# A change to a kernel

A Trainium2 kernel in Tile. Each change is traced through the code before it is run; then its result is given, and at the end why.

## The inputs

From the reference program:

~~~python
D_MODEL = 2048
BATCH = 1
SEQ = 512
DEPTH = 2
N_MIXERS = 2
N_RET_LAYERS = (DEPTH + 1) // 2
N_MLA_LAYERS = DEPTH // 2
EPS = 1e-6
ROPE_BASE = 10000.0
BLOCK = 128
RET_HEADS = 8
RET_DK = D_MODEL // RET_HEADS
RET_DV = 2 * RET_DK
RET_WIDTH = RET_HEADS * RET_DV
RET_QK = RET_HEADS * RET_DK
RET_IN = 2 * RET_QK + 2 * RET_WIDTH
MLA_HEADS = 16
MLA_NOPE = 128
MLA_ROPE = 64
MLA_V = 128
MLA_Q_RANK = 512
MLA_KV_RANK = 512
MLA_WIDTH = MLA_HEADS * MLA_V
MLA_IN = MLA_Q_RANK + MLA_KV_RANK + MLA_ROPE + MLA_WIDTH
kernel_name = "hybrid_retention_mla_adaln"
_drawn_inputs = setup_inputs
def setup_inputs(seed: int = 0) -> dict:
    key = jax.random.key(seed)
    ks = jax.random.split(key, 18)
    def w(k, shape, fan_in, gain=1.0):
        return jax.random.normal(k, shape, jnp.float32) * (gain * fan_in ** -0.5)
    def gain(k, shape):
        return 1.0 + 0.05 * jax.random.normal(k, shape, jnp.float32)
    x = jax.random.normal(ks[0], (BATCH, SEQ, D_MODEL), jnp.float32)
    c = jax.random.normal(ks[1], (BATCH, D_MODEL), jnp.float32)
    start = jax.random.randint(ks[2], (BATCH, 1), 0, 1024, dtype=jnp.int32)
    positions = start + jnp.arange(SEQ, dtype=jnp.int32)[None, :]
    return {
        "x": x,
        "c": c,
        "positions": positions,
        "ada_w": w(ks[3], (DEPTH, D_MODEL, 3 * D_MODEL), D_MODEL, 0.5),
        "ada_b": 0.01 * jax.random.normal(ks[4], (DEPTH, 3 * D_MODEL), jnp.float32),
        "norm_g": gain(ks[5], (DEPTH, D_MODEL)),
        "ret_w_in": w(ks[6], (N_RET_LAYERS, D_MODEL, RET_IN), D_MODEL),
        "ret_gn_g": gain(ks[7], (N_RET_LAYERS, RET_WIDTH)),
        "ret_w_out": w(ks[8], (N_RET_LAYERS, RET_WIDTH, D_MODEL), RET_WIDTH),
        "mla_w_in": w(ks[9], (N_MLA_LAYERS, D_MODEL, MLA_IN), D_MODEL),
        "mla_q_norm_g": gain(ks[10], (N_MLA_LAYERS, MLA_Q_RANK)),
        "mla_w_uq": w(ks[11], (N_MLA_LAYERS, MLA_Q_RANK, MLA_HEADS * (MLA_NOPE + MLA_ROPE)), MLA_Q_RANK),
        "mla_kv_norm_g": gain(ks[12], (N_MLA_LAYERS, MLA_KV_RANK)),
        "mla_w_ukv": w(ks[13], (N_MLA_LAYERS, MLA_KV_RANK, MLA_HEADS * (MLA_NOPE + MLA_V)), MLA_KV_RANK),
        "mla_w_out": w(ks[14], (N_MLA_LAYERS, MLA_WIDTH, D_MODEL), MLA_WIDTH),
        "final_norm_g": gain(ks[15], (D_MODEL,)),
    }
def setup_inputs(seed=0):
    import zlib
    import numpy as np
    out = dict(_drawn_inputs(seed))
    spreads = {}
    factors = {'ada_b': 5.757,
     'norm_g': 2.897,
     'ret_gn_g': 5.685,
     'mla_q_norm_g': 8.0,
     'mla_kv_norm_g': 8.0}
    for name, (base, spread) in spreads.items():
        noise = np.random.default_rng([zlib.crc32(name.encode()), seed]).standard_normal(out[name].shape)
        drawn = base * np.exp(spread * noise) if base else spread * noise
        out[name] = jnp.asarray(drawn.astype(out[name].dtype))
    for name, factor in factors.items():
        out[name] = (out[name] * factor).astype(out[name].dtype)
    return out
~~~

## The kernel

This version passes the check below. Parts that the changes do not touch are left out, as marked.

~~~python
import math
from contextlib import ExitStack, contextmanager
import concourse.bass as bass
import concourse.tile as tile
from concourse import mybir
from concourse.masks import make_causal_mask, make_identity
from concourse._compat import with_exitstack
F32 = mybir.dt.float32
F32R = mybir.dt.float32r
I32 = mybir.dt.int32
AF = mybir.ActivationFunctionType
ALU = mybir.AluOpType
AX = mybir.AxisListType
P = 128
T = 512
NT = T // P
D = 2048
KD = D // P
EPS = 1e-6
RH = 8
# ... lines 21 to 25 left out
def shape_constants():
# ... lines 27 to 32 left out
    gamma = 1.0 - np.exp2(-5.0 - np.arange(RH, dtype=np.float64))
# ... lines 34 to 58 left out
    out,
):
    nc = tc.nc
    PE, ACT, DVE, POOL = nc.tensor, nc.scalar, nc.vector, nc.gpsimd
    x, out = x[0], out[0]
    w_ret_in, w_ret_out = ret_w_in[0], ret_w_out[0]
    w_mla_in, w_uq, w_ukv, w_mla_out = mla_w_in[0], mla_w_uq[0], mla_w_ukv[0], mla_w_out[0]
    base = ctx.enter_context(tc.tile_pool(name="base", bufs=1))
    psum = ctx.enter_context(tc.tile_pool(name="psum", bufs=4, space=bass.MemoryType.PSUM))
    dram = ctx.enter_context(tc.tile_pool(name="dram", bufs=1, space=bass.MemoryType.DRAM))
# ... lines 69 to 75 stand in the diff
    gate_d = dram.tile([2, D], F32, name="gate_d")
    def big(name, dt=F32R):
        return base.tile([P, 2, T], dt, tag="big", bufs=16, name=name)
    def k4(name, dt=F32R):
        return base.tile([P, 2, T], dt, tag="k4", bufs=8, name=name)
    def k4b(name, dt=F32R):
        return base.tile([P, 2, T], dt, tag="k4b", bufs=4, name=name)
    def tmp(name, shape=(P, T)):
        return base.tile(list(shape), F32, tag="tmp", bufs=6, name=name)
    def acc(name):
        return psum.tile([P, T], F32, tag="acc", bufs=4, name=name)
    def aux(name):
        return psum.tile([P, T], F32, tag="aux", bufs=4, name=name)
    def small(name, n=1):
        return base.tile([P, n], F32, tag="small", bufs=24, name=name)
# ... lines 91 to 99 left out
    def rsqrt(src, n, mul, name):
        v = small(f"{name}_v", n)
        DVE.tensor_scalar(out=v, in0=src, scalar1=mul, scalar2=EPS, op0=ALU.mult, op1=ALU.add)
        r = small(f"{name}_r", n)
        POOL.tensor_tensor(out=r, in0=v, in1=mhalf[:, :n], op=ALU.pow)
        return r
    def split(src, hi, lo):
        ACT.copy(hi, src)
        DVE.tensor_sub(lo, src, hi.bitcast(F32))
    def load_w(parts, a, b, name, later=None, where=None):
        raw = base.tile([P, a, b], F32, tag="raw", bufs=3, name=f"{name}_raw")
        for dst, src in parts:
            nc.sync.dma_start(dst(raw), src)
        where = where or (("whi", 3), ("wlo", 3))
        hi, lo = (
            base.tile([P, a, b], F32R, tag=tag, bufs=n, name=f"{name}_{p}") for p, (tag, n) in zip(("hi", "lo"), where)
        )
        if later is None:
            split(raw, hi, lo)
        else:
            later.append(lambda: split(raw, hi, lo))
        return hi, lo
    def rows(w, u, n, c0, cn):
        return w[u * n * P : (u + 1) * n * P, c0 : c0 + cn].rearrange("(k p) n -> p k n", p=P)
    def whole(raw):
        return raw
# ... lines 126 to 129 left out
    def chunk(units, banks, lhs, rhs, evac, tail=1, order=None, seeded=False):
        nu, nb = len(units), len(banks)
# ... lines 132 to 134 left out
        for ui, (load, kts) in enumerate(units[: nu - tail]):
            w = load()
            steps = [(ki, b) for ki in range(len(kts)) for b in order]
            if ui == 0:
                steps = [(ki, b) for b in order for ki in range(len(kts))]
            for ki, b in steps:
                emit(w, kts, ki, b, ui == 0 and ki == 0, False)
            yield
        ws = [(load(), kts) for load, kts in units[nu - tail :]]
# ... lines 144 to 149 left out
    def run(gen, n=None, each=None):
        i = 0
        while n is None or i < n:
            if each is not None:
                each(i)
            if next(gen, StopIteration) is StopIteration:
# ... lines 156 to 169 left out
    vrows = tmp("vrows", (P, 2, P))
    DVE.memset(vrows[:, 1, :], 0.0)
    for r0, n, which, src in (
# ... lines 173 to 179 left out
    ):
        POOL.dma_start(vrows[r0 : r0 + n, which, :], src.rearrange("(r p) -> r p", p=P))
# ... lines 182 to 188 left out
    def modulate(i, ps_shift, ps_scale, k0, n):
        if ps_shift is not None:
            DVE.tensor_add(b_col[i][:, k0 : k0 + n], ps_shift, bias_c[i][:, k0 : k0 + n])
        if ps_scale is not None:
            s = small(f"mod{i}_{k0}", n)
            DVE.tensor_add(s, ps_scale, bias_c[i][:, KD + k0 : KD + k0 + n])
            return DVE.scalar_tensor_tensor(
                out=a_col[i][:, k0 : k0 + n], in0=s, scalar=1.0,
                in1=norm_c[i][:, k0 : k0 + n], op0=ALU.add, op1=ALU.mult,
            )
    def columns(ps, name):
        mc = small(name, 4)
        junk = tmp(f"{name}_d")
        for b in range(4):
            DVE.scalar_tensor_tensor(
                out=junk[:, b * P : (b + 1) * P], in0=ps[:, b * P : (b + 1) * P], scalar=1.0, in1=ident,
                op0=ALU.mult, op1=ALU.mult, accum_out=mc[:, b : b + 1],
            )
        return mc
    def make_h(i, kt, src, dst):
        sc, bi = a_col[i][:, kt : kt + 1], b_col[i][:, kt : kt + 1]
        ACT.activation(dst[:, 0, :], src, AF.Identity, bias=bi, scale=sc)
        hf = tmp(f"h{i}_{kt}f")
        ACT.activation(hf, src, AF.Identity, bias=bi, scale=sc)
# ... lines 213 to 215 left out
    def rotary_tables(cos, sin, col, signed, name, queue):
        pos_i = base.tile([P, T], I32, tag="tmp", bufs=6, name=f"{name}_pi")
# ... lines 218 to 220 left out
        DVE.tensor_scalar(out=r, in0=r, scalar1=rt[:, col : col + 1], scalar2=None, op0=ALU.mult)
        magic = 1.5 * 2.0**23
        DVE.tensor_scalar(out=k, in0=r, scalar1=1.0 / (2 * math.pi), scalar2=magic, op0=ALU.mult, op1=ALU.add)
        DVE.tensor_scalar(out=k, in0=k, scalar1=-magic, scalar2=None, op0=ALU.add)
        yield
        DVE.tensor_scalar(out=kh, in0=k, scalar1=magic * 2048, scalar2=None, op0=ALU.add)
        DVE.tensor_scalar(out=kh, in0=kh, scalar1=-magic * 2048, scalar2=None, op0=ALU.add)
        DVE.tensor_sub(k, k, kh)
        yield
        rest, step = 2 * math.pi, 2.0**-9
        for _ in range(4):
            part = math.floor(rest / step) * step
            rest -= part
            step *= 2.0**-12
            for q in (kh, k):
                DVE.scalar_tensor_tensor(out=r, in0=q, scalar=-part, in1=r, op0=ALU.mult, op1=ALU.add)
            yield
        lim = 3.1415925
        DVE.tensor_scalar(out=r, in0=r, scalar1=lim, scalar2=-lim, op0=ALU.min, op1=ALU.max)
        DVE.scalar_tensor_tensor(out=k, in0=r, scalar=-1.0, in1=r, op0=ALU.mult, op1=ALU.max)
        yield
        ACT.activation(sin, r, AF.Sin)
        ACT.activation(cos, k, AF.Sin, bias=rt[:, 3:4], scale=-1.0)
        if signed:
            DVE.tensor_scalar(out=sin, in0=sin, scalar1=rt[:, 2:3], scalar2=None, op0=ALU.mult)
# ... lines 246 to 258 left out
    def qk_parts(h, u):
        return [
            (lambda raw: raw[:, :, 0:256], rows(w_ret_in, u, 2, h * 256, 256)),
            (lambda raw: raw[:, :, 256:512], rows(w_ret_in, u, 2, 2048 + h * 256, 256)),
# ... lines 263 to 274 left out
    def first_load(kind, u):
        cn = 384 if kind == "g" else 512
        tags = (("k4b", 4), ("k4b", 4)) if kind == "g" else (("whi", 3), ("wlo", 3))
        raw = base.tile([P, 2, cn], F32, tag="raw", bufs=3, name=f"{kind}0_{u}_raw")
        c0 = {"v": 4096, "g": 8192}.get(kind)
        for dst, src in qk_parts(0, u) if kind == "qk" else [(whole, rows(w_ret_in, u, 2, c0, cn))]:
            nc.sync.dma_start(dst(raw), src)
        def prepare():
            hl = [base.tile([P, 2, cn], F32R, tag=t, bufs=n, name=f"{kind}0_{u}_{t}{i}") for i, (t, n) in enumerate(tags)]
            split(raw, *hl)
            loaded[kind, u] = hl
        return prepare
# ... lines 287 to 292 left out
    def add_row(am, aw, k, first):
        ck = cact[:, k : k + 1]
        if first:
            ACT.activation(am, aw[:, k % 2], AF.Identity, scale=ck)
        else:
            DVE.scalar_tensor_tensor(out=am, in0=aw[:, k % 2], scalar=ck, in1=am, op0=ALU.mult, op1=ALU.add)
    def sum_columns(u, am, rest=()):
        ps = aux(f"mc_{u}")
# ... lines 301 to 309 left out
    def swap(old, new):
        if old is not None:
            partial[old] = []
            for b, ps in enumerate(banks[old]):
                keep = l0p.tile([P, T], F32, tag="part", bufs=5, name=f"part_{old}_{len(loaded)}_{b}")
                ACT.copy(keep, ps)
                partial[old].append(keep)
        banks[new] = [acc(f"{new}0_{len(loaded)}_{b}") for b in range(4)]
        for b, keep in enumerate(partial.pop(new, ())):
            ACT.copy(banks[new][b], keep)
# ... lines 320 to 333 left out
    def behind(*engines):
        with ExitStack() as stack:
            for e in engines:
                ins = next((i for i in reversed(nc.cur_bb.bb.instructions) if i.engine == e), None)
                if ins is not None:
# ... lines 339 to 343 left out
    xs = [[big(f"x_{t}_{j}", F32) for j in range(2)] for t in range(NT)]
# ... lines 345 to 350 left out
    for i in range(NU):
        first_aw.append(queued(load_shift_scale, 0, i))
# ... lines 353 to 355 left out
    def square(t):
        ACT.activation(k4b(f"x_sq_{t}_0", F32), xs[t][0], AF.Square, accum_out=ss[t][:, 0:1])
        DVE.scalar_tensor_tensor(
            out=k4b(f"x_sq_{t}_1", F32), in0=xs[t][1], scalar=1.0, in1=xs[t][1], op0=ALU.mult, op1=ALU.mult,
# ... lines 360 to 364 left out
    def normalise(t):
        ACT.activation(xs[t][0], xs[t][0], AF.Identity, scale=norm[t])
        DVE.tensor_scalar(out=xs[t][1], in0=xs[t][1], scalar1=norm[t], scalar2=None, op0=ALU.mult)
    tables_d = dram.tile([2 * P, T], F32, name="tables_d")
# ... lines 369 to 382 left out
    def transpose(kt):
        ps = aux(f"xT_ps_{kt}")
# ... lines 385 to 390 left out
        return lambda: ACT.copy(xT[kt // 2][:, kt % 2, :], ps)
# ... lines 392 to 402 left out
    def make_first(u, mc):
# ... lines 404 to 411 left out
        for kt in (2 * u, 2 * u + 1):
            hT[kt] = big(f"hT_{kt}")
# ... lines 414 to 418 left out
    for u in range(NU):
# ... lines 420 to 459 left out
        else:
            for b, ps in enumerate(banks["v"]):
                st = tmp(f"v0_st{b}")
                queued(ACT.copy, st, ps)
                POOL.dma_start(v_d[b * P : (b + 1) * P, :], st)
# ... lines 465 to 467 left out
            for n, t in enumerate(ret_tables):
                POOL.dma_start(tables_d[n * P : (n + 1) * P, :], t)
# ... lines 470 to 477 left out
    def keep_rows(ps, dst_d, r0, name, func=AF.Identity, own=None):
        st = lpp.tile([P, T], F32, tag="st", bufs=2, name=name) if own is None else own(name)
        ACT.activation(st, ps, func)
        POOL.dma_start(dst_d[r0 : r0 + P, :], st)
# ... lines 482 to 490 left out
    def form_sums(u):
        e, o = (tmp(f"h_{2 * u + i}_f") for i in range(2))
# ... lines 493 to 499 left out
        for i in range(2):
            s = sums_tile(2 * u + i)
            split(f[:, 2 * i : 2 * i + 2, :], s[:, :, 0, :], s[:, :, 1, :])
            sums[2 * u + i] = s
    def form(n, u, b):
# ... lines 505 to 511 left out
    class Step:
        def __init__(self, load=None, prepare=None, multiply=None, follow=None, rows=0, sums=None, banks_free=False):
            self.units = [(load, prepare)] if load else []
            self.multiply, self.follow = multiply, follow or (lambda: None)
            self.rows, self.sums, self.banks_free = rows, sums, banks_free
            self.beside = {"load": [], "form": [], "multiply": []}
    def plain_steps(nu, kn, parts, cn, name, take, n, lhs, rhs, evac, **kw):
        banks = {}
        def step(u):
            w = {}
            def load():
                w["raw"] = base.tile([P, kn, cn], F32, tag="raw", bufs=3, name=f"{name}_{u}_r")
                for dst, src in parts(u):
                    nc.sync.dma_start(dst(w["raw"]), src)
            def prepare():
                w["hl"] = [
                    base.tile([P, kn, cn], F32R, tag=tag, bufs=3, name=f"{name}_{u}_{tag[1]}") for tag in ("whi", "wlo")
                ]
                split(w["raw"], *w["hl"])
            def multiply():
# ... lines 532 to 537 left out
                for ki, b in order:
                    last = u == nu - 1 and ki == kn - 1
                    mm3(banks[b], lhs(w["hl"], ki, u * kn + ki, b), rhs(w["hl"], ki, u * kn + ki, b), u + ki == 0, last)
# ... lines 541 to 544 left out
            return Step(load, prepare, multiply, follow, **{k: v(u) for k, v in kw.items()})
        return [step(u) for u in range(nu)]
# ... lines 547 to 549 left out
    def raw_tile(shape, name):
        turn[0] += 1
        if turn[0] % 2:
            return base.tile(shape, F32, tag="raw", bufs=3, name=f"{name}_r")
# ... lines 554 to 558 left out
    def seven_steps(h):
        x_, s_, y_, z_, m1, m4, m5 = ([None] * 2 for _ in range(7))
        def block(kt, j):
            return wvg[kt * P : (kt + 1) * P, j, h * T : (h + 1) * T]
        def product(banks, n, u, w, first):
            for b in range(2):
                a = form(n, u, b)
# ... lines 566 to 568 left out
        def put_by(ps, name):
            m = tmp(name)
            ACT.copy(m, ps)
            return m
        def step(second, u):
            n = f"vg{h}_{int(second)}{u}"
            w = {}
            def load():
                e_shape = [P, T] if second else [P, 2, T]
                if second:
                    w["o"], w["e"] = raw_tile([P, 2, T], f"{n}o"), raw_tile(e_shape, f"{n}e")
                    nc.sync.dma_start(w["o"], block(2 * u + 1, slice(0, 2)))
                    nc.sync.dma_start(w["e"], block(2 * u, 1))
                else:
                    w["e"], w["o"] = raw_tile(e_shape, f"{n}e"), raw_tile([P, 2, T], f"{n}o")
                    nc.sync.dma_start(w["e"], block(2 * u, slice(0, 2)))
                    nc.sync.dma_start(w["o"], block(2 * u + 1, slice(0, 2)))
            def prepare():
                e, o = w["e"], w["o"]
                if not second:
                    eh, el = part_tiles([P, 2, T], f"{n}e")
                    DVE.tensor_sub(e[:, 1, :], e[:, 1, :], e[:, 0, :])
                    ACT.copy(eh, e)
                    DVE.tensor_sub(o[:, 1, :], o[:, 1, :], e[:, 1, :])
                    DVE.tensor_sub(o[:, 0, :], o[:, 0, :], o[:, 1, :])
                    DVE.tensor_sub(el, e, eh.bitcast(F32))
                    oh, ol = part_tiles([P, 2, T], f"{n}o")
                    ACT.copy(oh, o)
                    DVE.tensor_sub(ol, o, oh.bitcast(F32))
                    w["b11"], w["t1"] = halves((eh, el), 2)
                    w["t4"], w["t2"] = halves((oh, ol), 2)
                else:
                    oh, ol = part_tiles([P, 2, T], f"{n}o")
                    ACT.copy(oh, o)
                    DVE.tensor_sub(e, o[:, 1, :], e)
                    DVE.tensor_sub(ol, o, oh.bitcast(F32))
                    eh, el = part_tiles([P, T], f"{n}e")
                    ACT.copy(eh, e)
                    DVE.tensor_sub(el, e, eh.bitcast(F32))
                    w["b21"], w["b22"] = halves((oh, ol), 2)
                    w["t3"] = (eh, el)
            def multiply():
# ... lines 611 to 623 left out
            def follow():
# ... lines 625 to 633 left out
                if second and u == KD // 2 - 1:
                    for b in range(2):
                        keep_rows(x_[b], v_d, h * T + b * P, f"v{h}_st{b}")
                    for b in range(2):
                        keep_rows(s_[b], g_d, h * T + b * P, f"g{h}_st{b}", AF.Silu, tmp)
                    for b in range(2):
                        r0 = h * T + (2 + b) * P
                        DVE.tensor_add(m4[b], m4[b], y_[b])
                        POOL.dma_start(v_d[r0 : r0 + P, :], m4[b])
                        DVE.tensor_add(m5[b], m5[b], y_[b])
                        ACT.activation(m5[b], m5[b], AF.Silu)
                        POOL.dma_start(g_d[r0 : r0 + P, :], m5[b])
            return Step(load, prepare, multiply, follow, rows=int(second and (u % 2 == 1 or (h > 5 and u > 0))))
        return [step(second, u) for second in (False, True) for u in range(KD // 2)]
    def qk_parts_of(h):
        return lambda u: qk_parts(h, u)
    def in_turn(i):
        return None if i % 2 else tmp
    steps = plain_steps(
# ... lines 653 to 656 left out
    for h in range(1, RH):
        if h < 6:
            steps += plain_steps(
                8, 2, qk_parts_of(h), 512, f"qk{h}", acc, 4,
                lambda w, ki, kt, b: w_block(w, ki, b), lambda w, ki, kt, b: act_row(hT[kt]),
                lambda b, ps, h=h: keep_rows(ps, qk_d, (4 * h + b) * P, f"qk{h}_st{b}", own=in_turn(b)),
# ... lines 663 to 666 left out
        steps += seven_steps(h)
    ripe, summed, clock = [], [], [0]
    def later_modulation(pool, pieces, tags=("bm", "bw")):
        for i, sect, part in pieces:
# ... lines 671 to 673 left out
            for k in range(KD):
# ... lines 675 to 678 left out
                def add(aw=aw, am=am, k=k, what=(name, i, sect, part, am)):
                    ck = cact[:, k : k + 1]
                    if k == 0:
                        DVE.tensor_scalar(out=am, in0=aw, scalar1=ck, scalar2=None, op0=ALU.mult)
                    else:
                        DVE.scalar_tensor_tensor(out=am, in0=aw, scalar=ck, in1=am, op0=ALU.mult, op1=ALU.add)
                    if k == KD - 1:
                        ripe.append((clock[0], what))
                yield add
    def sum_modulation(age=2):
        while ripe and clock[0] - ripe[0][0] >= age:
            name, i, sect, part, am = ripe.pop(0)[1]
            if sect < 2:
# ... lines 692 to 696 left out
                summed.append((name, i, sect, part, None, ps))
                continue
            for j in range(2):
# ... lines 700 to 702 left out
                brow = tmp(f"{name}_brow{j}")
                POOL.dma_start(brow[0:1, :], ada_b[i : i + 1, sect * D + n0 : sect * D + n0 + 512])
                summed.append((name, i, sect, n0, brow, ps))
    def use_modulation():
        while summed:
            name, i, sect, part, brow, ps = summed.pop(0)
            if sect < 2:
                mc = ps[:, 0:8]
                modulate(i, mc if sect == 0 else None, mc if sect == 1 else None, part * 8, 8)
                continue
            row = tmp(f"{name}_row{part}")
            DVE.tensor_add(row[0:1, :], ps[0:1, :], brow[0:1, :])
            POOL.dma_start(gate_d[i : i + 1, part : part + 512], row[0:1, :])
    pools = {}
    def l1_tile(tag, bufs, name, shape=(P, T), dt=F32):
        return pools["l1"].tile(list(shape), dt, tag=tag, bufs=bufs, name=name)
    def odd(name):
# ... lines 720 to 726 stand in the diff
        DVE.tensor_mul(t1, b1, sin if second else cos)
        DVE.tensor_mul(t2, b2, cos if second else sin)
        (DVE.tensor_add if second else DVE.tensor_sub)(t1, t1, t2)
        split(t1, dst[:, 0, :], dst[:, 1, :])
    def retention(h, own, own2=None):
        raws, sg, qk, v, s_hl, aside, ys, yn = {}, [], [], [], [], {}, [], []
        def fetch(key, tag, src_d, r0):
            raws[key] = l1_tile(tag, 4, f"{key}_{h}_r")
            nc.sync.dma_start(raws[key], src_d[r0 : r0 + P, :])
        def load_qk(n):
            for j in range(2):
                fetch(f"qk{n}{j}", "ld", qk_d, (4 * h + 2 * n + j) * P)
        def load_decay():
            aside["dec"] = l1_tile("dec", 1, f"dec_{h}")
            nc.sync.dma_start(aside["dec"], decay[h])
        def load_v():
            for t in range(NT):
                fetch(f"v{t}", "yn", v_d, h * T + t * P)
        def load_gates():
            for j in range(4):
                sg.append(l1_tile("sg", 5, f"sg_{h}_{j}"))
                nc.sync.dma_start(sg[j], g_d[h * T + j * P : h * T + (j + 1) * P, :])
        def rope(n, j):
            dst = (own2 or own)(f"qk_{h}_{n}_{j}p")
            rope_half(raws[f"qk{n}0"], raws[f"qk{n}1"], j == 1, dst, f"rope_{h}_{n}_{j}")
            qk.append(dst)
        def scores():
            aside["s"] = []
            for m in range(NT):
                n = T - m * P
                ps = aux(f"s_{h}_{m}")
# ... lines 758 to 760 left out
                aside["s"].append(ps)
        def decay_scores():
            for m, ps in enumerate(aside["s"]):
                n = T - m * P
                st = tmp(f"s_{h}_{m}f")
                DVE.tensor_mul(st[:, :n], ps[:, :n], aside["dec"][:, :n])
                if m < 3:
                    dst = k4b(f"sT_{h}_{m}")
                    s_hl.append((dst[:, 0, :n], dst[:, 1, :n]))
                    if m == 1:
                        spare = dst
                else:
                    s_hl.append((spare[:, 0, 384:512], spare[:, 1, 384:512]))
                split(st[:, :n], *s_hl[m])
        def split_v():
            for t in range(NT):
                v.append(own(f"v_{h}_{t}"))
                split(raws[f"v{t}"], v[t][:, 0, :], v[t][:, 1, :])
        def values():
            for i in range(NT):
# ... lines 781 to 784 left out
                ys.append(ps)
        def group_norm():
            stats = small(f"bn_{h}", 2 * NT)
            for i in range(NT):
                st = l1_tile("st6", 4, f"st_{h}_{i}", (P, 6))
# ... lines 790 to 795 left out
            DVE.scalar_tensor_tensor(
                out=nmr, in0=stats.rearrange("p (i s) -> p i s", s=2)[:, :, 0], scalar=-1.0, in1=r,
                op0=ALU.mult, op1=ALU.mult,
            )
            for i in range(NT):
                y = l1_tile("yn", 4, f"yn_{h}_{i}")
                ACT.activation(y, ys[i], AF.Identity, bias=nmr[:, i : i + 1], scale=r[:, i : i + 1])
                yn.append(y)
        def gate():
            if h > 0:
                for y, g in zip(yn, sg):
                    DVE.tensor_mul(y, y, g)
        def transposes():
            aside["yT"] = []
            for j in range(4):
                ps = aux(f"yT_{h}_{j}")
# ... lines 812 to 841 stand in the diff
            for kind, fn in piece.items():
                block[first + i].beside[kind].append(fn)
# ... lines 844 to 850 stand in the diff
        block += plain_steps(
            8, 2, qk_parts_of(h), 512, f"qk{h}", acc, 4,
            lambda w, ki, kt, b: w_block(w, ki, b), lambda w, ki, kt, b: act_row(hT[kt]),
            lambda b, ps, h=h: keep_rows(
                ps, qk_d, (4 * h + b) * P, f"qk{h}_st{b}",
                own=tmp if h == 6 else lambda name: l1_tile("yn", 4, name),
            ),
        )
    n_p = len(steps)
    light(block, ())
    steps += block
    heads = [retention(0, k4), retention(1, k4, odd)]
    x1 = []
    ss1 = [small(f"x1_ss{t}", 4) for t in range(NT)]
    NU1 = 4
    def x1_block(t, r):
        if not x1:
            x1.extend([k4(f"x1_{t_}_{j}", F32) for j in range(2)] for t_ in range(NT))
        return x1[t][r // 2][:, r % 2, :]
    o1_banks = {}
    def seed(n, r, t):
        o1_banks[n, r, t] = (aux if n == 3 and r in (1, 2) else acc)(f"o1_{n}_{r}_{t}")
        if n > 0:
# ... lines 874 to 880 stand in the diff
    def load_gate(r):
        o1_gates[r] = l1_tile("sg", 5, f"o1_gate{r}")
        nc.sync.dma_start(o1_gates[r], gate_d[0][r * T : (r + 1) * T].partition_broadcast(P))
    def x1_out(r, t):
        g, v = tmp(f"o1_g{r}_{t}"), x1_block(t, r)
        DVE.tensor_mul(g, o1_banks[3, r, t], o1_gates[r])
        DVE.tensor_add(v, g, o1_res[t, r])
# ... lines 888 to 903 stand in the diff
            w.append(base.tile([P, kn, cn], F32, tag="raw", bufs=3, name=f"o1_{n}_{r}_{u}_r"))
            nc.sync.dma_start(w[0], rows(w_ret_out[2 * n * T : 2 * (n + 1) * T], u, kn, r * T, cn))
        def prepare():
            hl = [base.tile([P, kn, cn], F32R, tag=t, bufs=b, name=f"o1_{n}_{r}_{u}_{t}{i}") for i, (t, b) in enumerate(where)]
            split(w[0], *hl)
            w[:] = hl
        return w, (load, prepare)
    def o1_product(n, w, kt, ki, t, r, cols=slice(0, T), last=False):
        hi, lo = o1_in[n, kt // 2]
        a = tuple(p[:, kt % 2, t * P : (t + 1) * P] for p in (hi, lo))
# ... lines 914 to 919 left out
    def round_steps(n, r, done):
        res = []
        for u in range(NU1):
            w, unit = o1_unit(n, r, u, 2, T)
            step = Step()
            step.units = [unit]
            def multiply(u=u, w=w):
# ... lines 927 to 937 left out
            step.multiply, step.follow = multiply, follow
            res.append(step)
        return res
    def go_on(n, r, after):
        def done(t):
            if after is None:
                o1_banks[n + 1, r, t] = o1_banks[n, r, t]
                return
            keep_sums(n, r, t)
            seed(n, after, t)
        return done
    for n in range(3):
        block = []
        cols = range(4) if n % 2 == 0 else range(3, -1, -1)
# ... lines 952 to 958 stand in the diff
    order = [(r, t) for r in range(2) for t in range(NT)]
    for u in range(4):
        step = Step()
        step.units = [[wide[0]], [wide[1]], [wide[2], wide[4]], [wide[3], wide[5]]][u]
        step.units = [unit for _, unit in step.units]
        step.multiply = lambda u=u: [
            o1_product(3, wide[u][0], u, 0, t, r, slice(r * T, (r + 1) * T)) for r, t in order
        ]
        block.append(step)
    for t in range(NT):
        step = Step()
        step.units = [wide[u][1] for u in (6, 7)] if t == 0 else []
        step.multiply = lambda t=t: [one_token(t, r) for r in range(2)]
        step.follow = lambda t=t: (x1_out(0, t), x1_out(1, t), x1_token(t))
        block.append(step)
    def one_token(t, r):
        if (t, r) == (3, 1):
            queued(h2_pair, 0, 0, 8)
        for u in range(4, 8):
            o1_product(3, wide[u][0], u, 0, t, r, slice(r * T, (r + 1) * T), u == 7)
    def write_whole(t):
        some = o1_in[3, 0][0]
        o1_banks[3, 2, t] = aux(f"o1_3_2_{t}")
        PE.matmul(o1_banks[3, 2, t], some[:, 0, 0:P], some[:, 0, :], start=True, stop=True)
    for t in range(NT):
        block[2].beside["multiply"].append(lambda t=t: write_whole(t))
        block[3].beside["form"].append(lambda t=t: ACT.copy(o1_banks[3, 2, t], x1_block(t, 2)))
        block[5].beside["form"].append(lambda t=t: seed(3, 0, t))
        block[0].beside["load"].append(lambda t=t: load_residual(3, t, "yn"))
        block[2].beside["load"].append(lambda t=t: load_residual(2, t, "ld"))
        block[5].beside["load"].append(lambda t=t: load_residual(0, t, "yn"))
        block[9].beside["load"].append(lambda t=t: load_residual(1, t, "ld"))
    for r, i in ((3, 0), (2, 2), (0, 5), (1, 6)):
        block[i].beside["load"].append(lambda r=r: load_gate(r))
    block[1].banks_free = True
# ... lines 994 to 1009 stand in the diff
            ps = aux(f"x1T_{tp}_{kt}")
            for ki in range(2):
                for t in (2 * tp, 2 * tp + 1):
                    k_ = kt + ki
                    o = ki * 256 + (t % 2) * P
                    PE.transpose(
                        ps[:, o : o + P],
                        x1[t][k_ // 8][:, (k_ % 8) // 4, (k_ % 4) * P : (k_ % 4 + 1) * P],
                        ident,
                    )
            for ki in range(2):
                k_ = kt + ki
                if h2[k_] is None:
                    h2[k_] = big(f"h2_{k_}")
                sc, bi = a_col[1][:, k_ : k_ + 1], b_col[1][:, k_ : k_ + 1]
                src = ps[:, ki * 256 : (ki + 1) * 256]
                hi, lo = (h2[k_][:, a, tp * 256 : (tp + 1) * 256] for a in range(2))
                hf = tmp(f"h2f_{tp}_{k_}")[:, :256]
                ACT.activation(hi, src, AF.Identity, bias=bi, scale=sc)
                if ki == 0:
                    ACT.activation(hf, src, AF.Identity, bias=bi, scale=sc)
                else:
                    DVE.tensor_scalar(out=hf, in0=src, scalar1=sc, scalar2=bi, op0=ALU.mult, op1=ALU.add)
                DVE.tensor_sub(lo, hf, hi.bitcast(F32))
    def x1_token(t):
        s1 = small(f"x1_s1_{t}")
        DVE.tensor_reduce(out=s1, in_=ss1[t], axis=AX.X, op=ALU.add)
        r = rsqrt(s1, 1, 1.0 / D, f"x1_{t}")
        ACT.activation(x1[t][0], x1[t][0], AF.Identity, scale=r)
        DVE.tensor_scalar(out=x1[t][1], in0=x1[t][1], scalar1=r, scalar2=None, op0=ALU.mult)
        if t == 3:
            h2_pair(0, 8, KD)
            h2_pair(1, 0, KD)
    def all_rows():
        yield from later_modulation(lpp, [(i, s_, n) for i, s_ in ((0, 2), (1, 0)) for n in range(2)])
        while "l1" not in pools:
# ... lines 1046 to 1059 stand in the diff
    n_loaded = 3
    n_prepared = prepare_for(0)
    for b in range(4):
        queued(keep_rows, qk0[b], qk_d, b * P, f"qk0_st{b}", AF.Identity, in_turn(b))
    for b in range(3):
        queued(keep_rows, g0[b], g_d, b * P, f"g0_st{b}", AF.Silu, tmp)
    for i, step in enumerate(steps):
        clock[0] = i
        if i == n_p:
            lp.__exit__(None, None, None)
            l1 = tc.tile_pool(name="l1", bufs=1)
            pools["l1"] = l1.__enter__()
            with behind(S_):
                for n, name in enumerate(("cos", "sin")):
                    rotary.append(rot(pools["l1"], name))
                    nc.sync.dma_start(rotary[n], tables_d[n * P : (n + 1) * P, :])
        with behind(S_):
            while n_loaded < min(n_prepared + 3, len(loads)):
                loads[n_loaded]()
                n_loaded += 1
            for load in step.beside["load"]:
                load()
        n_prepared += prepare_for(i + 1)
        with behind(V_, A_):
            use_modulation()
            for form_ in step.beside["form"]:
                form_()
        with behind(T_):
            if step.banks_free:
                sum_modulation()
        with behind(T_):
            step.multiply()
        with behind(T_):
            for multiply in step.beside["multiply"]:
                multiply()
        with behind(V_, A_):
# ... lines 1096 to 1098 left out
            if step.sums is not None:
                form_sums(step.sums)
        if i + 1 < len(steps):
            for _ in range(steps[i + 1].rows):
                with behind(S_):
                    fetched += [f for f in (next(later, None),) if f is not None]
        with behind(V_, A_, T_):
            step.follow()
    assert next(later, None) is None and not fetched and not ripe and not summed
    l1.__exit__(None, None, None)
    def out_projection(
        tile_, src_d, w, gate, res, name, keep, stage_out, first_hooks, after_token, once=False, seeded=False, final=True
    ):
# ... lines 1112 to 1114 left out
        def lhs(w_, ki, kt, t):
            hi, lo = w_[1]
            return hi[:, kt % 2, t * P : (t + 1) * P], lo[:, kt % 2, t * P : (t + 1) * P]
        def evac(t, r, ps):
            dst = keep[t][r // 2][:, r % 2, :]
            if not final:
                ACT.copy(dst, ps)
                return
            if r not in gates:
                gates[r] = tile_("gate", f"{name}_gate{r}")
                nc.sync.dma_start(gates[r], gate[r * T : (r + 1) * T].partition_broadcast(P))
            xr = tile_("res", f"{name}_xr{r}_{t}")
            nc.sync.dma_start(xr, res[t * P : (t + 1) * P, r * T : (r + 1) * T])
            g = tmp(f"{name}_g{r}_{t}")
# ... lines 1129 to 1132 left out
        def parts(r, u):
            r = 0 if once else r
            if u not in ins:
                ins[u] = (
                    base.tile([P, 2, T], F32, tag="raw", bufs=3, name=f"{name}_in{u}") if once
                    else big(f"{name}_in{u}", F32)
                )
                nc.sync.dma_start(ins[u], src_d[u * 2 * P : (u + 1) * 2 * P, :].rearrange("(k p) n -> p k n", p=P))
            if (r, u) not in split_ins:
                own = big if once else k4b
                hi, lo = own(f"{name}_h{r}_{u}"), own(f"{name}_l{r}_{u}")
                split(ins[u], hi, lo)
                split_ins[r, u] = (hi, lo)
# ... lines 1146 to 1149 left out
        def bank(f, r, t):
            ps = f(f"{name}_{r}_{t}")
            if seeded:
                if f is aux:
                    some = parts(0, 0)[0]
                    PE.matmul(ps, some[:, 0, 0:P], some[:, 0, :], start=True, stop=True)
                ACT.copy(ps, keep[t][r // 2][:, r % 2, :])
# ... lines 1157 to 1174 left out
        run(
            chunk(
                [
                    (lambda u=u: unit(2, u, 1, 2 * T, 2 * (("big", 16),) if nk - 4 <= u < nk - 2 else None), [u])
# ... lines 1179 to 1186 left out
    def next_row():
        clock[0] += 1
        with behind(V_, S_):
# ... lines 1190 to 1192 left out
            fetched[:] = [f for f in (next(later, None),) if f is not None]
# ... lines 1194 to 1197 left out
    def low_rank(c0, g_c, name):
        cn = [None] * NT
        def evac(t, ps):
            junk = tmp(f"{name}_sq{t}")
# ... lines 1202 to 1205 left out
            ACT.activation(cn[t], ps, AF.Identity, scale=r)
# ... lines 1207 to 1212 left out
        def finish_():
            res = []
            for j in range(4):
# ... lines 1216 to 1219 left out
                ACT.activation(dst[:, 0, :], ps, AF.Identity, scale=g_c[:, j : j + 1])
                f = tmp(f"{name}T_{j}f")
                DVE.tensor_scalar(out=f, in0=ps, scalar1=g_c[:, j : j + 1], scalar2=None, op0=ALU.mult)
                DVE.tensor_sub(dst[:, 1, :], f, dst[:, 0, :].bitcast(F32))
                res.append(dst)
# ... lines 1225 to 1228 left out
    for _ in rotary_tables(cos2, sin2, 1, True, "mla", nc.sync):
        pass
    fin_kv = low_rank(512, kvn_c, "ckv")
    def rope_quads(ps, name):
        sw, t1 = tmp(f"{name}_sw"), tmp(f"{name}_t1")
        for qd in range(4):
            ACT.copy(sw[32 * qd : 32 * qd + 32, :], ps[32 * (qd ^ 1) : 32 * (qd ^ 1) + 32, :])
# ... lines 1236 to 1239 left out
    def rope_keys(ps):
        split(rope_quads(ps, "kr"), kr[:, 0, :], kr[:, 1, :])
    def rope_queries(ps, dst, name):
        t1 = rope_quads(ps, name)
        for s in range(2):
            own, other = (slice(64 * (s ^ j), 64 * (s ^ j) + 64) for j in range(2))
            ACT.copy(dst[own, s, :], t1[own, :])
            DVE.tensor_sub(dst[other, s, :], t1[own, :], dst[own, s, :].bitcast(F32))
    kr = big("kr")
    def kr_unit(u):
        raw = base.tile([P, 8, 64], F32, tag="raw", bufs=3, name=f"kr_raw{u}")
        nc.sync.dma_start(raw, rows(w_mla_in, u, 8, 1024, 64))
        hi = base.tile([P, 8, 2, 64], F32R, tag="whi", bufs=3, name=f"kr_hi{u}")
        lo = base.tile([P, 8, 2, 64], F32R, tag="wlo", bufs=3, name=f"kr_lo{u}")
        for j in range(2):
            split(raw, hi[:, :, j, :], lo[:, :, j, :])
        return hi, lo
# ... lines 1257 to 1274 left out
    assert next(later, None) is None and not fetched and not ripe and not summed
    later = later_modulation(l2p, [(1, 2, n) for n in range(2)])
    for gi in range(4):
        def g2_evac(b, ps, gi=gi):
            sgs = l2p.tile([P, T], F32, tag="sg", bufs=3, name=f"sgs_{gi}_{b}")
            ACT.activation(sgs, ps, AF.Silu)
            r0 = (gi * 4 + b) * P
            POOL.dma_start(sg2_d[r0 : r0 + P, :], sgs)
# ... lines 1283 to 1295 left out
    scale = 192.0**-0.5
    def attention(h, qn, qr, kn, v, s):
        pn = []
        for i in range(NT):
# ... lines 1300 to 1308 left out
            DVE.tensor_scalar(out=nb, in0=mx, scalar1=-scale, scalar2=None, op0=ALU.mult)
            p_ = l2p.tile([P, T], F32, tag="pp", bufs=5, name=f"p_{h}_{i}")
            sm = small(f"sm_{h}_{i}")
            ACT.activation(p_[:, :n], ps[:, :n], AF.Exp, bias=nb, scale=scale, accum_out=sm)
            rs = small(f"rs_{h}_{i}")
            DVE.reciprocal(rs, sm)
            DVE.tensor_scalar(out=p_[:, :n], in0=p_[:, :n], scalar1=rs, scalar2=None, op0=ALU.mult)
            pn.append(p_)
# ... lines 1317 to 1320 left out
        for j, ms in ((0, (0,)), (1, (1, 3)), (2, (2,))):
# ... lines 1322 to 1326 left out
            split(ptb[j][:, :w], pt[j][:, 0, :w], pt[j][:, 1, :w])
# ... lines 1328 to 1338 left out
        sg = l2p.tile([P, T], F32, tag="sg", bufs=3, name=f"sg2_{h}")
        nc.sync.dma_start(sg, sg2_d[h * P : (h + 1) * P, :])
        o2 = l2p.tile([P, T], F32, tag="o2", bufs=2, name=f"o2_{h}")
        DVE.tensor_mul(o2, po, sg)
        POOL.dma_start(o2_d[h * P : (h + 1) * P, :], o2)
        yield
    def pair_tiles(pr):
        qn = [big(f"qn_{pr}_{s}") for s in range(2)]
        qr = big(f"qr_{pr}")
        kn = [big(f"kn_{pr}_{s}") for s in range(2)]
        v = [base.tile([P, 2, 2, 256], F32R, tag="big", bufs=16, name=f"v2_{pr}_{j}") for j in range(2)]
        return qn, qr, kn, v
    def uq_chunk(pr, qn, qr):
        def unit(u):
            raw = base.tile([P, 2, 384], F32, tag="raw", bufs=3, name=f"uq_raw{pr}_{u}")
            nc.sync.dma_start(raw, rows(w_uq, u, 2, pr * 384, 384))
            hi = base.tile([P, 2, 384], F32R, tag="whi", bufs=3, name=f"uq_hi{pr}_{u}")
            lo = base.tile([P, 2, 384], F32R, tag="wlo", bufs=3, name=f"uq_lo{pr}_{u}")
            r4 = raw.rearrange("p k (s n) -> p k s n", s=2)
            for o0, n, i0 in ((0, 128, 0), (256, 64, 128)):
                split(
                    r4[:, :, :, i0 : i0 + n],
                    *(a[:, :, o0 : o0 + 2 * n].rearrange("p k (s n) -> p k s n", s=2) for a in (hi, lo)),
                )
            return hi, lo
        def evac(b, ps):
            if b < 2:
                split(ps, qn[b][:, 0, :], qn[b][:, 1, :])
# ... lines 1367 to 1372 left out
    def ukv_chunk(pr, kn, v):
# ... lines 1374 to 1384 left out
        def evac(b, ps):
            if b < 2:
                split(ps, kn[b][:, 0, :], kn[b][:, 1, :])
            elif b % 2 == 1:
                j = (b - 2) // 2
                split(vb[j].rearrange("p (t n) -> p t n", t=2), v[j][:, :, 0, :], v[j][:, :, 1, :])
# ... lines 1391 to 1417 left out
    def l2_tile(kind, name):
        tag, bufs = {"res": ("pp", 5), "gate": ("sg", 3), "final": ("o2", 2)}[kind]
        return l2p.tile([P, T], F32, tag=tag, bufs=bufs, name=name)
    fgs = {}
    def x2_out(t, r, v):
# ... lines 1423 to 1425 left out
        junk = tmp(f"x2_sq{t}_{r}")
        ACT.activation(junk, v, AF.Square, accum_out=ss2[t][:, r : r + 1])
        DVE.tensor_mul(v, v, fgs[r])
    def x2_token(t):
        s1 = small(f"x2_s1_{t}")
        DVE.tensor_reduce(out=s1, in_=ss2[t], axis=AX.X, op=ALU.add)
        r = rsqrt(s1, 1, 1.0 / D, f"x2_{t}")
        ACT.activation(x2[t][0], x2[t][0], AF.Identity, scale=r)
        DVE.tensor_scalar(out=x2[t][1], in0=x2[t][1], scalar1=r, scalar2=None, op0=ALU.mult)
# ... lines 1435 to 1444 left out
def kernel(**inputs):
# ... lines 1446 to 1455 left out
    for name, a in named:
        arrays[name] = a
        args.append(nc.dram_tensor(name, a.shape, _mybir.dt.from_np(a.dtype), kind="ExternalInput").ap())
    args.append(nc.dram_tensor("out_0_dram", (1, T, D), _mybir.dt.float32, kind="ExternalOutput").ap())
# ... lines 1460 to 1463 left out
~~~

## The check

Each version is built for the chip and then run in the instruction-level simulator with its race detector on. The run must end, and the outputs must be finite and agree with the reference within bounds. A version can fail by a data race, a semaphore race, a deadlock, NaN or inf, wrong values, a read of memory that it has not written, or a refusal by the build. The simulator fills memory that was never written with NaN and refuses most reads of bytes that still belong to an earlier tile. Tile gives a tile its slot at its first write; tiles of one tag take their slots in the order in which the code first writes them, while other ready work may be reordered; a deadlock over slots is found when the kernel is built.

## Change 1, to the kernel above

~~~diff
--- before.py
+++ after.py
@@ -69,7 +69,6 @@
     qk_d = dram.tile([RH * T, T], F32, name="qk_d")
     v_d = dram.tile([RH * T, T], F32, name="v_d")
     g_d = dram.tile([RH * T, T], F32, name="g_d")
-    y2_d = dram.tile([RH * T, T], F32, name="y2_d")
     x1_d = dram.tile([T, D], F32, name="x1_d")
     sg2_d = dram.tile([D, T], F32, name="sg2_d")
     o2_d = dram.tile([D, T], F32, name="o2_d")
@@ -720,7 +719,7 @@
         n_odd[0] += 1
         return l1_tile("odd1" if n_odd[0] > 2 else "odd0", 2, name, (P, 2, T), F32R)
     n_odd = [0]
-    rotary = []
+    rotary, o1_in = [], {}
     def rope_half(b1, b2, second, dst, name):
         cos, sin = rotary
         t1, t2 = (tmp(f"{name}_t{i}") for i in range(2))
@@ -812,30 +811,39 @@
                 for i in range(NT):
                     PE.transpose(ps[:, i * P : (i + 1) * P], yn[i][:, j * P : (j + 1) * P], ident)
                 aside["yT"].append(ps)
-        def store():
+        def form_input():
             for j, ps in enumerate(aside["yT"]):
-                y2 = l1_tile("y2", 2, f"y2_{h}_{j}")
+                if j % 2 == 0:
+                    hi, lo = (big(f"o1_{p}{h}_{j}") for p in "hl")
+                    o1_in[h // 2, h % 2 * 2 + j // 2] = hi, lo
                 gn = gn_c[:, h * 4 + j : h * 4 + j + 1]
-                if h > 0:
-                    ACT.activation(y2, ps, AF.Identity, scale=gn)
+                hj, lj = hi[:, j % 2, :], lo[:, j % 2, :]
+                f = tmp(f"y2_{h}_{j}")
+                if h == 0:
+                    DVE.scalar_tensor_tensor(out=f, in0=ps, scalar=gn, in1=sg[j], op0=ALU.mult, op1=ALU.mult)
+                    ACT.copy(hj, f)
                 else:
-                    DVE.scalar_tensor_tensor(out=y2, in0=ps, scalar=gn, in1=sg[j], op0=ALU.mult, op1=ALU.mult)
-                r0 = (h * 4 + j) * P
-                POOL.dma_start(y2_d[r0 : r0 + P, :], y2)
+                    ACT.activation(hj, ps, AF.Identity, scale=gn)
+                    if j % 2:
+                        ACT.activation(f, ps, AF.Identity, scale=gn)
+                    else:
+                        DVE.tensor_scalar(out=f, in0=ps, scalar1=gn, scalar2=None, op0=ALU.mult)
+                DVE.tensor_sub(lj, f, hj.bitcast(F32))
         return [
             {"load": lambda: load_qk(0)},
             {"form": lambda: rope(0, 0)},
-            {"load": lambda: load_qk(1), "form": lambda: rope(0, 1)},
-            {},
+            {"form": lambda: rope(0, 1)},
+            {"load": lambda: load_qk(1)},
             {"form": lambda: rope(1, 0)},
-            {"load": load_decay, "form": lambda: rope(1, 1)},
-            {},
+            {"form": lambda: rope(1, 1)},
             {"multiply": scores},
+            {"load": load_decay},
             {"load": load_v, "form": decay_scores},
             {"load": load_gates, "form": split_v, "multiply": values},
             {"form": group_norm},
-            {"form": gate, "multiply": transposes},
-            {"form": store},
+            {"form": gate},
+            {"multiply": transposes},
+            {"form": form_input},
         ]
     def place(pieces, block, first):
         for i, piece in enumerate(pieces):
@@ -844,7 +852,7 @@
     def light(block, which):
         for i in which:
             block[i].rows = 1
-        for i in range(4):
+        for i in (2, 3):
             block[i].banks_free = True
     block = []
     for h in (6, 7):
@@ -874,7 +882,7 @@
             ACT.copy(o1_banks[n, r, t], x1_block(t, r))
     def keep_sums(n, r, t):
         ACT.copy(x1_block(t, r), o1_banks[n, r, t])
-    o1_res, o1_gates, o1_in = {}, {}, {}
+    o1_res, o1_gates = {}, {}
     def load_residual(r, t, tag):
         o1_res[t, r] = l1_tile(tag, 4, f"o1_xr{r}_{t}")
         nc.sync.dma_start(o1_res[t, r], x[t * P : (t + 1) * P, r * T : (r + 1) * T])
@@ -888,16 +896,6 @@
         junk = tmp(f"x1_sq{t}_{r}")
         ACT.activation(junk, v, AF.Square, accum_out=ss1[t][:, r : r + 1])
         POOL.dma_start(x1_d[t * P : (t + 1) * P, r * T : (r + 1) * T], v)
-    def o1_input(n, u):
-        raw = []
-        r0 = (4 * n + u) * 2 * P
-        def load():
-            raw.append(l1_tile("in", 1, f"o1_in{n}_{u}", (P, 2, T)))
-            nc.sync.dma_start(raw[0], y2_d[r0 : r0 + 2 * P, :].rearrange("(k p) n -> p k n", p=P))
-        def prepare():
-            o1_in[n, u] = big(f"o1_h{n}_{u}"), big(f"o1_l{n}_{u}")
-            split(raw[0], *o1_in[n, u])
-        return load, prepare
     def o1_unit(n, r, u, kn, cn, where=(("whi", 3), ("wlo", 3))):
         w = []
         def load():
@@ -952,7 +950,7 @@
         for r, after in zip(cols, [*cols[1:], None]):
             block += round_steps(n, r, go_on(n, r, after))
         heads += [retention(2 * n + 2 + i, big) for i in range(2)]
-        light(block, (0, 1, 2, 3, 4, 6, 7, 11, 12, 13, 15))
+        light(block, (0, 2, 3, 4, 6, 7, 10, 11, 12, 14, 15))
         steps += block
     block = round_steps(3, 3, lambda t: x1_out(3, t)) + round_steps(3, 2, lambda t: (x1_out(2, t), seed(3, 1, t)))
     wide = [o1_unit(3, 0, u, 1, 2 * T, 2 * (("big", 16),) if u in (4, 5) else (("whi", 3), ("wlo", 3))) for u in range(8)]
@@ -994,16 +992,6 @@
     steps += block
     for h, pieces in enumerate(heads):
         place(pieces, steps, n_p + 16 * (h // 2) + 4 * (h % 2))
-    for n in range(4):
-        for u in range(4):
-            load, prepare = o1_input(n, u)
-            i = n_p + 16 * (n + 1) + u
-            if u < 2:
-                steps[i - 2].beside["load"].append(load)
-                steps[i].units.append((None, prepare))
-            else:
-                steps[i - 1].beside["load"].append(load)
-                steps[i - 1].beside["form"].append(prepare)
     h2 = [None] * KD
     def h2_pair(tp, k0, k1):
         for kt in range(k0, k1, 2):
@@ -1046,14 +1034,14 @@
             yield None
         yield from later_modulation(pools["l1"], [(1, 1, n) for n in range(2)], ("odd1", "odd0"))
     later = all_rows()
-    loads = [load for step in steps for load, _ in step.units if load is not None]
+    loads = [load for step in steps for load, _ in step.units]
     fetched = []
     def prepare_for(i):
         units = steps[i].units if i < len(steps) else ()
         with behind(V_, A_):
             for _, prepare in units:
                 prepare()
-        return sum(load is not None for load, _ in units)
+        return len(units)
     with behind(S_):
         for load in loads[:3]:
             load()
~~~

### Trace

1. The hunks in order.
- `y2_d` (DRAM) goes.
- `o1_in` is declared earlier, beside `rotary`.
- `store` becomes `form_input`. It writes `big` pairs `o1_h..`/`o1_l..`, keyed `(h // 2, h % 2 * 2 + j // 2)`, through a `tmp` tile `f`, from the aux banks of `yT`. Tag `y2` goes.
- The piece list grows from 13 entries to 14. `scores` moves from 7 to 6, `load_decay` from 5 to 7, `load_qk(1)` from 2 to 3, `transposes` from 11 to 12, and the final form from 12 to 13. `gate` stays at 11, `group_norm` at 10, `values` at 9.
- `light` sets `banks_free` on steps 2 and 3 only; the `rows` indices change.
- `o1_input` (tag `in`) and its placement go.
- `loads` and `prepare_for` drop their None cases.

2. Do the new inputs exist before `o1_product` reads them? Heads start at `n_p + 16 * (h // 2) + 4 * (h % 2)`, so `form_input` falls at n_p+13 for head 0 and n_p+17 for head 1. Each later pair adds 16. Block n starts at n_p+16(n+1) and unit u is read first at +u. Units 0 and 1 (head 0) are formed at 13 and read from 16. Units 2 and 3 (head 1) are formed at 17 and read from 18. For the last pair, 61 and 65 stand against 64 and 66. Both halves `j % 2` of each tile are written within the one call, so the order holds.

3. Do 16 `big` slots suffice? At n_p+13, `hT` holds 16, but hT_0 to hT_3 have their last reads in steps n_p+8 and n_p+9 (qk7, u=0,1), so four slots come free. At n_p+25: 8 of `o1_in[0]`, 4 of v head 2, 4 of qk head 3, which makes 16. At n_p+29: 8 of `o1_in[0]` at most, 4 of head 2's new pair, 4 of v head 3, again 16. Head 3's form at 33 comes after block 0 ends at 31. It fits exactly.

4. Operands: `ACT.activation(hj, ps, ...)` reads PSUM and writes F32R in SBUF. `DVE.scalar_tensor_tensor` has one PSUM tensor input, `ps`, with `sg[j]` in SBUF. The Trainium skill's PSUM page allows a VectorE instruction one PSUM tensor input, so these stand.

5. Modulation counts. `light` has 11 entries before and after; three blocks give 33 calls for 2 × 16 = 32 l1 rows. If the last row is the tenth entry of block 2 (index 14), its add falls by n_p+63 at the latest. `block[1].banks_free` lies at n_p+65, so the age of 2 is met. The code around `fetched` is left out, but there is room for a step's delay.

6. Aux banks, 4 slots. Head A: scores 6 to form 8, then transposes 12 to form 13. Head B: scores 10 to form 12, transposes 16 to form 17. Decay at form 12 precedes transposes at multiply 12. `sum_modulation` at block steps 2 and 3 (18, 19) comes after form 17. Where `values` takes its banks is left out.

7. Tag `sg`, 5 slots. Head 0 now reads `sg[j]` in `form_input` at 13, and head 1's `load_gates` is also at 13, issued earlier in the step. Its DMAs wait for that form. The form needs the transposes of step 12 and nothing behind those DMAs on the sync queue, because weights are loaded ahead. No cycle arises here.

8. Tag `yn`, 4 slots. Its users are `fetch(f"v{t}", "yn", ...)`, `y = l1_tile("yn", 4, ...)` in `group_norm`, and the evacuation of qk7: `own=tmp if h == 6 else lambda name: l1_tile("yn", 4, name)`. Head 1 starts at n_p+4: v loads at 12, split at 13, `group_norm` writes four `yn_1_i` at 14, `gate` at 15, `transposes` at 4+12 = 16. Every j of `transposes` reads all four `yn[i]`, so all four slots stay held until the last j of step 16.

9. When does qk7 evacuate? The block has 8 steps for head 6 and 8 for head 7, so u=7 of head 7 is step n_p+15. Its sums finish there (`last = u == nu - 1 and ki == kn - 1`) and `keep_rows` must follow, in `step.follow()` of step 15. The body is partly left out, but these banks must be emptied before the next acc tiles. It writes four `yn` tiles, first-written after the `yn_1_i`, and each needs a slot that only step 16's transposes release. Before the change `transposes` was piece 11, hence in the multiply part of step 15, ahead of that follow.

10. Can PE reach those transposes? In step 16, `step.multiply()` comes first: block 0's first round multiplies into `acc` tiles (`seed` uses `aux` only for n == 3). Tag `acc` has 4 slots, all held by qk7's four banks until `ACT.activation(st, ps, func)` reads them. The transposes are traced afterwards, `with behind(T_): for multiply in step.beside["multiply"]`, so they are queued behind the last matmul on PE. `behind`'s tail is left out, but its visible head picks the engine's last instruction for this purpose.

11. The cycle: ACT's write of `qk7_st0` waits for a `yn` slot. That slot waits for PE's `transposes` of head 1. Those stand behind the o1 matmuls of step 16. The first of those waits for an `acc` bank that only the ACT write of `qk7_st0` frees. Does any spare slot break it? `yn` has 4 and `yn_1_0..3` fill it; `acc` has 4 and qk7 fills it. Neither tag has a spare.

12. Later heads: no `keep_rows` into `yn` occurs, and `load_residual(3, t, "yn")` at n_p+64 stands in the same step as head 7's transposes (52+12 = 64). It is a DMA that PE does not need in that step, so it merely waits.

13. Weighing: the new reads of `o1_in` are ordered and `big` fits with none to spare. The shift of `transposes` past step 15's evacuation closes a slot cycle on every schedule that respects the queued PE order. The forecast is a deadlock over slots, found when the kernel is built. The remaining doubt lies in the unprinted ends of `behind` and `follow`.

Verdict before the run: it deadlocks (chance of passing: 7 in 100).

### Result

The version deadlocked.

~~~text
DeadlockException: Deadlock detected!
Tile qk7_st0_8571 (needed by I-8572, InstActivation from kernel.py::479) is waiting for a slot of tag 'yn' of pool 'l1' (bufs=4); all of that tag's slots are held by yn_1_0_8502, yn_1_1_8504, yn_1_2_8506, yn_1_3_8508.
Tile o1_0_1_0_r_8642 (needed by I-8643, InstDMACopy from kernel.py::903) is waiting for a slot of tag 'raw' of pool 'base' (bufs=3); all of that tag's slots are held by o1_0_0_1_r_8475, o1_0_0_2_r_8534, o1_0_0_3_r_8583.
Tile o1_0_0_0_8593 (needed by I-8594, InstMatmult from kernel.py::915) is waiting for a slot of tag 'acc' of pool 'psum' (bufs=4); all of that tag's slots are held by qk7_0_8051, qk7_1_8052, qk7_2_8053, qk7_3_8054.
If the tiles on a line above must be live at the same time, raise bufs= for their tag or give some of them another tag.
  line 1448, in kernel: with _tile.TileContext(nc) as tc:
~~~

## Trying a fix

Step 11 found this cycle: `qk7_st0` waits on `yn_1_0` to `yn_1_3`, and `o1_0_0_0` on the four `acc` banks of qk7. The `raw` line with `o1_0_1_0_r` follows from that stall. The evacuation needs a tag that step 16's transposes do not release.

~~~diff
--- before.py
+++ after.py
@@ -862,5 +862,5 @@
             lambda b, ps, h=h: keep_rows(
                 ps, qk_d, (4 * h + b) * P, f"qk{h}_st{b}",
-                own=tmp if h == 6 else lambda name: l1_tile("yn", 4, name),
+                own=tmp,
             ),
         )
~~~

With `tmp`, ACT can empty qk7's banks before head 1's transposes; each staging tile is then freed by its POOL DMA. Head 0's `f` tiles end at n_p+13 and head 1's start at n_p+17, so six slots should serve the four stagings. The new piece order stays intact. The remaining risk is a later fault hidden by this deadlock, chiefly `big` at exactly 16 tiles or the modulation timing in left-out code. Chance of passing: 83 in 100.

The patched version passed the check.

The pass confirms that `own=tmp` breaks the cycle and that `big` and the modulation timing hold in the patched version, which was not run on a chip. The patch cures the fault: the stagings no longer need a `yn` slot. It adds no order beyond sharing the six `tmp` slots, and gives up only qk7's separate staging tag. The printed lines show no second place to mend.

## Why change 1 failed

The deciding rule comes from the check's slot rule and the order of the code: a slot is taken at a tile's first write and comes back only after that tile's last access, here its last reader. A write that empties a bank therefore must not wait for a slot whose last reader stands, on its engine, behind work that needs the same bank.

On a chip. The build stops while the instructions are being ordered, so no program exists and nothing reaches a chip.

The trace in hindsight. The forecast was right, by the true cause; steps 8 to 11 decided it.

Step 7, "Its DMAs wait for that form", is false for one DMA: `sg` has five slots and head 0 holds four, so the first gate of head 1 takes the fifth and three wait.

Step 8's list, "Its users are", leaves out `load_residual(3, t, "yn")` and `load_residual(0, t, "yn")`; step 12 names only the former. These had no part in this message.

Steps 9 and 10 rested on unprinted parts of `follow` and `behind`; the result bears out the queued order. The patched version passed with the change's modulation steps and both residual loads still in `yn`, so neither hid a second fault.

To carry over. When a piece that last reads a full tag's tiles moves later, list every other first write of that tag between the old place and the new one. Then check whether the delayed reader stands, on its engine, behind work that needs banks or other slots which those writes would free.
